# A change to a kernel

A Trainium2 kernel in raw Bass. Each change is traced through the code before it is run; then its result is given, and at the end why.

## The inputs

From the reference program:

~~~python
D_MODEL = 1024
BATCH = 1
SEQ = 512
DEPTH = 1
CHUNK = 64
N_BACK = 8
BAND = (N_BACK + 1) * CHUNK
N_HEADS = 8
HEAD_DIM = 64
ATTN_WIDTH = N_HEADS * HEAD_DIM
REL_CLIP = 256
SG_BLOCK = 128
SG_GROUPS = 4
SG_WIDTH = 512
SG_GROUP_DIM = SG_WIDTH // SG_GROUPS
IN_WIDTH = 3 * ATTN_WIDTH + 2 * SG_WIDTH + 2 * D_MODEL
N_EXPERTS = 32
TOP_K = 4
D_FF = D_MODEL
SWIGLU_LIMIT = 7.0
SWIGLU_ALPHA = 1.702
MOE_BLOCK = 128
EPS = 1e-6
kernel_name = "chunked_attn_gmlp_gated_moe_block"
_drawn_inputs = setup_inputs
def setup_inputs(seed: int = 0) -> dict:
    key = jax.random.key(seed)
    ks = jax.random.split(key, 24)
    f32 = jnp.float32
    def nrm(k, shape, scale):
        return jax.random.normal(k, shape, f32) * scale
    return {
        "x": nrm(ks[0], (BATCH, SEQ, D_MODEL), 1.0),
        "norm1_g": 1.0 + nrm(ks[1], (DEPTH, D_MODEL), 0.02),
        "w_in": nrm(ks[2], (DEPTH, D_MODEL, IN_WIDTH), D_MODEL ** -0.5),
        "q_norm_g": 1.0 + nrm(ks[3], (DEPTH, HEAD_DIM), 0.02),
        "k_norm_g": 1.0 + nrm(ks[4], (DEPTH, HEAD_DIM), 0.02),
        "rel_bias": nrm(ks[5], (DEPTH, N_HEADS, 2 * REL_CLIP + 1), 0.5),
        "sg_ln_g": 1.0 + nrm(ks[6], (DEPTH, SG_WIDTH), 0.02),
        "sg_ln_b": nrm(ks[7], (DEPTH, SG_WIDTH), 0.02),
        "sg_w": nrm(ks[8], (DEPTH, SG_GROUPS, SG_BLOCK, SG_BLOCK), SG_BLOCK ** -0.5),
        "sg_b": 1.0 + nrm(ks[9], (DEPTH, SG_GROUPS, SG_BLOCK), 0.02),
        "w_branch_a": nrm(ks[10], (DEPTH, ATTN_WIDTH, D_MODEL), ATTN_WIDTH ** -0.5),
        "w_branch_b": nrm(ks[11], (DEPTH, SG_WIDTH, D_MODEL), SG_WIDTH ** -0.5),
        "w_out": nrm(ks[12], (DEPTH, D_MODEL, D_MODEL), D_MODEL ** -0.5),
        "norm2_g": 1.0 + nrm(ks[13], (DEPTH, D_MODEL), 0.02),
        "router_w": nrm(ks[14], (DEPTH, D_MODEL, N_EXPERTS), D_MODEL ** -0.5),
        "router_b": nrm(ks[15], (DEPTH, N_EXPERTS), 0.01),
        "w_gate_up": nrm(ks[16], (DEPTH, N_EXPERTS, D_MODEL, 2 * D_FF), D_MODEL ** -0.5),
        "b_gate_up": nrm(ks[17], (DEPTH, N_EXPERTS, 2 * D_FF), 0.01),
        "w_down": nrm(ks[18], (DEPTH, N_EXPERTS, D_FF, D_MODEL), D_FF ** -0.5),
        "b_down": nrm(ks[19], (DEPTH, N_EXPERTS, D_MODEL), 0.01),
    }
def setup_inputs(seed=0):
    import zlib
    import numpy as np
    out = dict(_drawn_inputs(seed))
    spreads = {}
    factors = {'q_norm_g': 3.838,
     'k_norm_g': 4.602,
     'sg_ln_g': 2.678,
     'sg_ln_b': 8.988,
     'sg_b': 2.817,
     'b_gate_up': 8.0,
     'b_down': 8.0,
     'router_b': 3.766}
    for name, (base, spread) in spreads.items():
        noise = np.random.default_rng([zlib.crc32(name.encode()), seed]).standard_normal(out[name].shape)
        drawn = base * np.exp(spread * noise) if base else spread * noise
        out[name] = jnp.asarray(drawn.astype(out[name].dtype))
    for name, factor in factors.items():
        out[name] = (out[name] * factor).astype(out[name].dtype)
    return out
~~~

## The kernel

This version passes the check below. Parts that the changes do not touch are left out, as marked.

~~~python
from contextlib import ExitStack
import concourse.bass as bass
from concourse import mybir
ALU = mybir.AluOpType
ACT = mybir.ActivationFunctionType
AX_X = mybir.AxisListType.X
F32 = mybir.dt.float32
I32 = mybir.dt.int32
BF16 = mybir.dt.bfloat16
U32 = mybir.dt.uint32
P = 128
SLOTS = 12
CHUNK = 2048
QUEUE = 3
REG = 2048
NEG = -1e30
def block_kernel(nc, x, norm1_g, w_in, q_norm_g, k_norm_g, rel_bias, sg_ln_g, sg_ln_b, sg_w, sg_b,
                 w_branch_a, w_branch_b, w_out, norm2_g, router_w, router_b,
                 w_gate_up, b_gate_up, w_down, b_down, out):
    _, S, D = x.shape
    H, REL = rel_bias.shape[1:]
    DH = q_norm_g.shape[1]
    G = sg_w.shape[1]
    SGW = sg_ln_g.shape[1]
    AW = H * DH
    E = router_w.shape[2]
    FF = w_down.shape[2]
    TOPK = 4
    CLIP = (REL - 1) // 2
    LIMIT, ALPHA, EPS = 7.0, 1.702, 1e-6
    T = S // P
    KD = D // P
# ... lines 33 to 35 left out
    ROUNDS = {64: [(0, 0, 256), (0, 256, 256)], 96: [(0, 0, 512), (1, 0, 256)], 128: [(0, 0, 512), (0, 512, 512)]}
    EXTRA = S * TOPK // P - 1
    PAIRC = 256
    assert T == 4 and KD == 8 and FT == 8 and AW == 512 and SGW == 512 and DH == 64 and G == 4
    UNITS = 8 + 4 + 8 + 8 + 4
    U_BASE, B_BASE, A_BASE, O_BASE = 8, 12, 20, 28
# ... lines 42 to 51 left out
    for kind, base, col in (("b", B_BASE, gb0), ("a", A_BASE, ga0)):
# ... lines 53 to 82 left out
    with ExitStack() as ctx:
        def sb(name, shape, dt=F32):
            return ctx.enter_context(nc.sbuf_tensor(name, shape, dt))
        def sem(name):
            return ctx.enter_context(nc.semaphore(name))
        ring = sb("ring", [P, SLOTS, CHUNK])
        work = sb("work", [P, 13 * REG])
        def region(r, off, n):
            return work[:, r * REG + off:r * REG + off + n]
        xin = region(0, 0, 2 * REG).rearrange("p (t d) -> p t d", t=T)
        qk_rows = [region(r, 0, REG).rearrange("p (t n) -> p t n", t=T) for r in (0, 1)]
        merged = region(0, 0, 2 * REG).rearrange("p (m s) -> p m s", m=KD)
        hT = region(2, 0, 2 * REG).rearrange("p (k s) -> p k s", k=KD)
        x2 = region(2, 0, 2 * REG).rearrange("p (t d) -> p t d", t=T)
# ... lines 97 to 105 left out
        scratch = region(11, 0, 1024)
# ... lines 107 to 116 left out
        g2 = region(12, 0, 1024)
        rw = region(12, 1024, KD * E).rearrange("p (k e) -> p k e", k=KD)
        h2 = region(4, 0, 2 * REG).rearrange("p (t d) -> p t d", t=T)
# ... lines 120 to 129 stand in the diff
        prob = rt[:, 1120:1120 + TOPK * T].rearrange("p (t k) -> p t k", t=T)
        psum_t = rt[:, 1140:1140 + T]
        neg_t = rt[:, 1144:1144 + T]
        col_cnt = rt[0:E, 1150:1151]
        col_fl = rt[0:E, 1152:1155]
        col_nb = rt[0:E, 1156:1157]
        col_base = rt[0:E, 1158:1159]
        col_eb = rt[0:E, 1160:1162]
        col_code = rt[0:E, 1164:1165]
        oh_x = rt[0:E, 1170:1170 + 3 * (EXTRA + 1)].rearrange("p (b j) -> p b j", b=3)
# ... lines 140 to 152 left out
        wTe = region(6, 1024, 512)
        bd_rows = region(1, 0, 1024)
        ident = sb("ident", [P, P])
        ones = sb("ones", [P, P])
        before_m = sb("before_m", [P, P])
        rows = sb("rows", [P, P])
        colT = sb("colT", [P, 10 + KD])
        bguT = sb("bguT", [P, E * 2 * FT])
        eps = sb("eps", [P, 1])
        stat = sb("stat", [P, 16])
        rstd = sb("rstd", [P, 16])
        mean = sb("mean", [P, 8])
        smax = sb("smax", [P, 2])
        nmax = sb("nmax", [P, 2])
        ssum = sb("ssum", [P, 2])
        rsum = sb("rsum", [P, 2])
        pos = sb("pos", [P, T, E])
# ... lines 170 to 175 stand in the diff
        plan_i = sb("plan_i", [P, 6], I32)
        plan_w = sb("plan_w", [P, 6])
        tokn = sb("tokn", [P, T])
        table = sb("table", [1, 80], I32)
        N_AT, XE_AT, XB_AT, NX_AT = 0, E, E + EXTRA + 1, E + 2 * (EXTRA + 1)
        PJ = ctx.enter_context(nc.psum_tensor("PJ", [P, 2, 1024], F32))
        SBK = ctx.enter_context(nc.psum_tensor("SBK", [P, 2, 512], F32))
        TT = ctx.enter_context(nc.psum_tensor("TT", [P, 1024], F32))
        PT, PV = TT[:, 0:512], TT[:, 512:1024]
        YD = SBK[:, :, :].rearrange("p b n -> p (b n)")
        arrived = [sem(f"arrived{j}") for j in range(SLOTS)]
        x_in = [sem(f"x_in{t}") for t in range(T)]
        rows_in, gains_in, bias_in, sgw_in, rel_in_s, ln_in = (sem(n) for n in
            ("rows_in", "gains_in", "bias_in", "sgw_in", "rel_in_s", "ln_in"))
        rel_stored, relM_in, x_again, late_in = (sem(n) for n in ("rel_stored", "relM_in", "x_again", "late_in"))
        pool_made = sem("pool_made")
# ... lines 192 to 195 left out
        bias_turned, bias_ready = sem("bias_turned"), sem("bias_ready")
        sgw_turned, wT_ready = sem("sgw_turned"), sem("wT_ready")
        x_sq, x_std, xs_ready, x_turned, hT_ready = (sem(n) for n in
            ("x_sq", "x_std", "xs_ready", "x_turned", "hT_ready"))
        rel_ready = sem("rel_ready")
        unit_ready = sem("unit_ready")
        unit_free = [sem(f"unit_free{b}") for b in range(2)]
        qk_sq, qk_var, qk_std = sem("qk_sq"), sem("qk_var"), sem("qk_std")
        qk_turned, qk_ready, v_ready = sem("qk_turned"), sem("qk_ready"), sem("v_ready")
        vg_ready, vc_ready, vc_sq, v_var, v_std, vn_ready = (sem(n) for n in
            ("vg_ready", "vc_ready", "vc_sq", "v_var", "v_std", "vn_ready"))
        u_ready, mixed, sgu_ready = sem("u_ready"), sem("mixed"), sem("sgu_ready")
        scores_ready, smax_ready, exp_ready, probs_ready = (sem(n) for n in
            ("scores_ready", "smax_ready", "exp_ready", "probs_ready"))
# ... lines 210 to 223 stand in the diff
            ("gu_ready", "chunk_used", "gs_ready", "us_ready", "turned", "turned_read", "g_ready", "s_ready", "hh_ready"))
        yd_ready, y_ready, scattered = (sem(n) for n in ("yd_ready", "y_ready", "scattered"))
        plan_taken, first_used = sem("plan_taken"), sem("first_used")
        weights_turned, wTe_ready, bd_in, bias_added, biased = (sem(n) for n in
            ("weights_turned", "wTe_ready", "bd_in", "bias_added", "biased"))
        dve_chain, act_chain, pool_chain = sem("dve_chain"), sem("act_chain"), sem("pool_chain")
        def free_before(u):
            return u // 2
        def by_rows(eng, count, body):
            with eng.If(count < 65):
                body(64)
            with eng.Else():
                with eng.If(count < 97):
                    body(96)
                with eng.Else():
                    body(128)
                eng.nop()
# ... lines 241 to 246 left out
        def load(eng, at, most):
            return eng.value_load(table[0:1, bass.ds(at, 1)], min_val=0, max_val=most)
# ... lines 249 to 310 left out
        def _(pool):
            made = [0]
            def link(ins):
                made[0] += 1
                ins.then_inc(pool_made, 1)
                pool.wait_ge(pool_made, made[0])
# ... lines 317 to 331 left out
            nc.gpsimd.affine_select(out=sgw_rows, in_=sgw_rows, compare_op=ALU.is_ge, fill=0.0, base=0,
                                    pattern=[[0, G], [-1, P]], channel_multiplier=1).then_inc(sgw_masked, 1)
# ... lines 334 to 343 left out
            for table_, base, pattern in ((slots_128, 0, [[1, S]]), (slots_64, 0, [[0, 2], [1, 64]]),
                                          (slots_32, 64, [[0, 4], [1, 32]])):
                link(nc.gpsimd.iota(table_, pattern=pattern, base=base, channel_multiplier=0,
                                    allow_small_or_imprecise_dtypes=True))
            link(nc.gpsimd.memset(region(8, 1024, 1024), 0.0))
# ... lines 349 to 366 stand in the diff
                    for n_, (b, off) in enumerate(blocks):
                        nc.gpsimd.indirect_dma_start(
                            out=xg[:, off:off + D * b // P], out_offset=None, in_=folded(h2_rows, b),
# ... lines 370 to 372 left out
                if not first:
# ... lines 374 to 379 left out
            def scatter(n, item, first=False):
# ... lines 381 to 396 left out
                else:
                    by_rows(pool, n, go)
            gather(load(pool, N_AT, S), 0, first=True)
            gather(load(pool, N_AT + 1, S), 1)
            scatter(load(pool, N_AT, S), 0, first=True)
            with pool.Fori(1, E - 1) as i:
                n, nn = load(pool, i + N_AT, S), load(pool, i + (N_AT + 1), S)
# ... lines 404 to 409 stand in the diff
                    gather(None, b + E)
                    scatter(None, b + E)
                with pool.Else():
# ... lines 413 to 416 left out
        def _(act):
            made = [0]
            def link(ins):
                made[0] += 1
                ins.then_inc(act_chain, 1)
                act.wait_ge(act_chain, made[0])
            act.dma_start(rows[0:KD, :], norm1_g.rearrange("l (k p) -> (l k) p", p=P)).then_inc(rows_in, 16)
            for t in range(T):
                act.wait_ge(x_sq, t + 1)
                nc.scalar.activation(rstd[:, t:t + 1], stat[:, t:t + 1], ACT.Sqrt, bias=eps[:, 0:1],
                                     scale=1.0 / D).then_inc(x_std, 1)
# ... lines 428 to 476 left out
            def attend(s):
                if s < T * H:
# ... lines 479 to 482 left out
                    nc.scalar.activation(prow[:, a % 2, 0:n], srow[:, a % 2, 0:n], ACT.Exp,
                                         bias=nmax[:, a % 2:a % 2 + 1],
                                         accum_out=ssum[:, a % 2:a % 2 + 1]).then_inc(exp_ready, 1)
# ... lines 486 to 491 left out
                if s >= 3 and (s - 3) % 8 == 7:
                    hp = (s - 3) // 8
                    act.wait_ge(pv_done, 8 * (hp + 1))
                    nc.scalar.activation(qT[:, hp, :], PV, ACT.Copy).then_inc(attn_ready, 1)
            def open_gate(u):
                n = u - B_BASE
                act.wait_ge(unit_ready, u + 1)
                if n >= 2:
                    act.wait_ge(merged_ready, n - 1)
                nc.scalar.activation(gate[:, n % 2, :], PJ[:, u % 2, 0:512], ACT.Sigmoid).then_inc(gate_ready, 1)
            act.wait_ge(vn_ready, 2)
            for s in range(T * H + 3):
                attend(s)
                if s < T * H and s % 4 == 3:
# ... lines 506 to 529 stand in the diff
                        o = SIZES[size][blk][1] + c0
                        if n_ == 0:
                            act.wait_ge(gu_ready, item + 1)
                        nc.scalar.activation(gs[:, o:o + w], PJ[:, 0, o:o + w], ACT.Copy).then_inc(gs_ready, 1)
                return go
            def sigmoids(item):
                def go(size):
                    for n_, (blk, c0, w) in enumerate(ROUNDS[size]):
                        o = SIZES[size][blk][1] + c0
                        act.wait_ge(g_ready, item * 2 + (n_ + 1))
                        nc.scalar.activation(es[:, o:o + w], eg[:, o:o + w], ACT.Sigmoid, scale=ALPHA).then_inc(s_ready, 1)
                return go
            def turned_in(item):
                def go(size):
                    w = {64: 512, 96: 768, 128: 1024}[size]
                    act.wait_ge(xg_turned, item + 1)
                    nc.scalar.activation(xt[:, 0:w], YD[:, 0:w], ACT.Copy).then_inc(xT_ready, 1)
                return go
            def results(item):
                def go(size):
                    act.wait_ge(yd_ready, item + 1)
                    act.wait_ge(plan_taken, item + 1)
                    for n_, (b, off) in enumerate(SIZES[size]):
                        w = D * b // P
                        last = nc.scalar.activation(yrow[:, off:off + w], YD[:, off:off + w], ACT.Copy,
                                                    scale=plan_w[:, 4 + n_:5 + n_])
# ... lines 556 to 564 stand in the diff
                    by_rows(act, nn, turned_in(i + 1))
                by_rows(act, n, lambda size: (sigmoids(i)(size), results(i)(size)))
            item(0, n0, n1)
# ... lines 568 to 573 stand in the diff
                    for step in (turned_in, gate_rows, sigmoids, results):
                        step(b + E)(P)
                with act.Else():
                    act.nop()
        @block.vector
        def _(dve):
            made = [0]
            def link(ins):
                made[0] += 1
                ins.then_inc(dve_chain, 1)
                dve.wait_ge(dve_chain, made[0])
# ... lines 585 to 694 left out
            def merge(u):
                n, m = u - B_BASE, (u - B_BASE) % KD
                dve.wait_ge(gate_ready, n + 1)
                if n < KD:
                    nc.vector.tensor_tensor(merged[:, m, :], gate[:, n % 2, :], PJ[:, u % 2, 512:1024],
                                            ALU.mult).then_inc(unit_free[u % 2], 1)
                    dve.wait_ge(unit_free[u % 2], u // 2 + 1)
                    nc.vector.engine_nop().then_inc(merged_ready, 1)
                else:
                    dve.wait_ge(merged_ready, n)
                    nc.vector.tensor_tensor(gated, gate[:, n % 2, :], PJ[:, u % 2, 512:1024],
                                            ALU.mult).then_inc(unit_free[u % 2], 1)
                    dve.wait_ge(unit_free[u % 2], u // 2 + 1)
                    nc.vector.tensor_tensor(merged[:, m, :], merged[:, m, :], gated, ALU.add).then_inc(merged_ready, 1)
            for s in range(T * H + 1):
                attend(s)
                if s < T * H and s % 4 == 3:
# ... lines 712 to 798 stand in the diff
                    of_block = slots if slots is not None else {128: slots_128[:, 0:P], 64: slots_64, 32: slots_32}[b]
                    for t in range(T):
                        nc.vector.tensor_scalar(onehot[:, n_, t, :], of_block, pos[:, t, bass.ds(e, 1)], None,
                                                ALU.is_equal)
                nc.vector.tensor_copy(val_e[:, :, :], vals[:, :, bass.ds(e, 1), :].rearrange("p t o c -> p t (o c)")) \
# ... lines 804 to 806 left out
                nc.vector.tensor_reduce(plan_w[:, 0:2], found[:, :, 2:5], AX_X, ALU.add)
                nc.vector.tensor_reduce(tok_f[:], found[:, :, 0:2], AX_X, ALU.add).then_inc(dve_chain, 1)
                dve.wait_ge(dve_chain, base + at + 1)
                if size == P:
                    last = nc.vector.tensor_copy(plan_i[:, 0:1], tok_f[:, 0:1])
                else:
                    for n_, (b, _) in enumerate(blocks):
# ... lines 814 to 823 stand in the diff
                dve.wait_ge(dve_chain, base + at + 2)
            def take_plan(item, first=False):
                if not first:
# ... lines 827 to 829 left out
            def finish(e, item, base, at):
                def go(size):
                    c = at
                    def link_(ins):
# ... lines 834 to 836 left out
                        dve.wait_ge(dve_chain, base + c)
# ... lines 838 to 842 left out
                    for n_, (blk, c0, w) in enumerate(ROUNDS[size]):
                        b, off = SIZES[size][blk]
                        o, J = off + c0, P // b
# ... lines 846 to 848 left out
                        def bias(which):
# ... lines 850 to 856 left out
                        nc.vector.tensor_tensor(tiles(u), tiles(TT[:, u_at:u_at + w]), bias(1),
                                                ALU.add).then_inc(turned_read, 1)
# ... lines 859 to 861 left out
                        link_(nc.vector.scalar_tensor_tensor(u, u, 1.0, g, ALU.add, ALU.mult))
                        dve.wait_ge(s_ready, item * 2 + (n_ + 1))
                        nc.vector.tensor_tensor(h, u, s, ALU.mult).then_inc(hh_ready, 1)
# ... lines 865 to 875 stand in the diff
            with dve.Fori(1, E - 1) as i:
                base = i * STEP + B0
                n, nn = load(dve, i + N_AT, S), load(dve, i + (N_AT + 1), S)
                dve.wait_ge(plan_taken, i)
                dve.wait_ge(plan_ready, i + 1)
                shift_plan(base, 0)
# ... lines 882 to 886 left out
            base = (E - 1) * STEP + B0
# ... lines 888 to 909 left out
        def _(pe):
# ... lines 911 to 930 left out
            def by_tokens(u, lhs):
                if u < O_BASE + 2:
                    start_unit(u)
                else:
                    have(UNIT_CHUNK[u])
                    pe.wait_ge(x2_ready, u - O_BASE - 1)
                w = wchunk(UNIT_CHUNK[u], PAIRC)
                for t in range(T):
                    if u == 0:
                        pe.wait_ge(hT_ready, t + 1)
                    for k in range(KD):
                        last = mm(PJ[:, u % 2, t * PAIRC:(t + 1) * PAIRC], lhs[:, k, t * P:(t + 1) * P], w[:, k, :],
                                  start=(k == 0), stop=(k == KD - 1))
                last.then_inc(unit_ready, 1)
# ... lines 945 to 1049 left out
            for m in range(KD):
# ... lines 1051 to 1055 left out
                        attend(T * H + s)
                    pe.wait_ge(attn_ready, HP)
                else:
# ... lines 1059 to 1102 stand in the diff
                    for t in range(T):
                        last = mm(YD[:, VALS * n_:VALS * (n_ + 1)], onehot[:, n_, t, :], val_e[:, t, :], start=(t == 0),
                                  stop=(t == T - 1))
                last.then_inc(plan_there, 1)
            def turn_in(item):
                def go(size):
                    pe.wait_ge(gathered, item * 32 + 32)
                    for b, off in SIZES[size]:
                        for c in range(KD * b // P):
                            at = slice(off + c * P, off + (c + 1) * P)
                            last = nc.tensor.transpose(YD[:, at], xg[:, at], ident[:])
                    last.then_inc(xg_turned, 1)
                return go
            def arrived_in(j, item):
                pe.wait_ge(arrived[j], item * 16 + 16 * (SLOT_USES[j] + 1))
            def multiply(dst, lhs, b, off, tile, w, first, last_):
                J = P // b
# ... lines 1120 to 1130 left out
            def up(item, js):
                def go(size):
                    if js[0] == 0:
                        pe.wait_ge(xT_ready, item + 1)
                    for group in together(js, size):
                        for n_, (b, off) in enumerate(SIZES[size]):
                            for j in group:
                                if n_ == 0:
                                    arrived_in(j, item)
                                for w in range(2):
                                    last = multiply(PJ[:, w, :], xt, b, off, j, ring[:, j, w * FF:(w + 1) * FF],
                                                    j == 0, j == KD - 1)
                                if n_ == len(SIZES[size]) - 1:
                                    last.then_inc({0: first_used, KD - 1: gu_ready}.get(j, chunk_used), 1)
                return go
            def turn(item):
                def go(size):
                    for n_, (blk, c0, w) in enumerate(ROUNDS[size]):
                        o = SIZES[size][blk][1] + c0
                        pe.wait_ge(gs_ready, item * 2 + (n_ + 1))
                        pe.wait_ge(us_ready, item * 2 + (n_ + 1))
                        if n_ and size != 64:
                            pe.wait_ge(turned_read, item * 2 + n_)
                        for at, src in zip(turned_at(size, n_), (gs, us)):
                            for c in range(0, w, P):
                                last = nc.tensor.transpose(TT[:, at + c:at + c + P], src[:, o + c:o + c + P], ident[:])
                        last.then_inc(turned, 1)
                return go
            def down(item):
                def go(size):
                    waited = set()
                    for group in together(range(KD, SLOTS), size):
                        for n_, (b, off) in enumerate(SIZES[size]):
                            for j in group:
                                if n_ == 0:
                                    arrived_in(j, item)
                                for c in range(2):
                                    f = 2 * (j - KD) + c
                                    col = (f % (KD * b // P)) * P
                                    made = [k for k, (blk, c0, w) in enumerate(ROUNDS[size])
                                            if blk == n_ and c0 <= col < c0 + w][0]
                                    if made not in waited:
                                        pe.wait_ge(hh_ready, item * 2 + (made + 1))
                                        waited.add(made)
                                    last = multiply(YD, hh, b, off, f, ring[:, j, c * D:(c + 1) * D], f == 0, f == FT - 1)
# ... lines 1176 to 1186 stand in the diff
                    by_rows(pe, nn, turn_in(i + 1))
                by_rows(pe, n, turn(i))
                if nn is not None:
                    by_rows(pe, nn, up(i + 1, [0]))
                else:
                    pe.wait_ge(y_ready, i)
                by_rows(pe, n, down(i))
# ... lines 1194 to 1217 stand in the diff
                    pe.wait_ge(y_ready, b + E)
                    plan(b + E)
                    for step in (turn_in(b + E), up(b + E, list(range(KD))), turn(b + E), down(b + E)):
# ... lines 1221 to 1223 left out
_INS = ['x', 'norm1_g', 'w_in', 'q_norm_g', 'k_norm_g', 'rel_bias', 'sg_ln_g', 'sg_ln_b', 'sg_w', 'sg_b',
        'w_branch_a', 'w_branch_b', 'w_out', 'norm2_g', 'router_w', 'router_b',
# ... lines 1226 to 1242 left out
~~~

## The check

Each version is built for the chip and then run in the instruction-level simulator with its race detector on. The run must end, and the outputs must be finite and agree with the reference within bounds. A version can fail by a data race, a semaphore race, a deadlock, NaN or inf, wrong values, a read of memory that it has not written, or a refusal by the build. The simulator fills memory that was never written with NaN and refuses most reads of bytes that still belong to an earlier tile.

## Change 1, to the kernel above

~~~diff
--- before.py
+++ after.py
@@ -120,10 +120,11 @@
         h2T = region(6, 0, 2 * REG).rearrange("p (k s) -> p k s", k=KD)
         rt = region(0, 0, 2 * REG)
         TE = T * E
-        logits, chosen, weight, hit, before, place_a = (
-            rt[:, n * TE:(n + 1) * TE].rearrange("p (t e) -> p t e", t=T) for n in range(6))
-        rb_all = rt[:, 6 * TE:6 * TE + E]
-        iota_e = rt[:, 6 * TE + E:6 * TE + 2 * E]
+        logits, weight, hit, before, place_a = (
+            rt[:, n * TE:(n + 1) * TE].rearrange("p (t e) -> p t e", t=T) for n in range(5))
+        hits = rt[:, 1280:1280 + TOPK * TE].rearrange("p (t k e) -> p t k e", t=T, k=TOPK)
+        rb_all = region(8, 768, E)
+        iota_e = region(8, 768 + E, E)
         top = rt[:, 1024:1024 + 8 * T].rearrange("p (t k) -> p t k", t=T)
         top_i = rt[:, 1056:1056 + 8 * T].rearrange("p (t k) -> p t k", t=T).bitcast(U32)
         top_f = rt[:, 1088:1088 + 8 * T].rearrange("p (t k) -> p t k", t=T)
@@ -170,6 +171,9 @@
         VALS = 5
         vals = sb("vals", [P, T, E, VALS], BF16)
         val_e = sb("val_e", [P, T, VALS], BF16)
+        chosen = sb("chosen", [P, T, E], BF16)
+        ones_b = sb("ones_b", [P, P], BF16)
+        before_b = sb("before_b", [P, P], BF16)
         tok_f = sb("tok_f", [P, 2])
         tile_0 = sb("tile_0", [P, T])
         copy_no = sb("copy_no", [P, 2])
@@ -210,14 +214,14 @@
         probs_turned, pcol_ready, pv_done, attn_ready = (sem(n) for n in
             ("probs_turned", "pcol_ready", "pv_done", "attn_ready"))
         gate_ready, merged_ready = sem("gate_ready"), sem("merged_ready")
-        x2_ready, x2_sq, x2_var, x2_std, h2_ready = (sem(n) for n in
-            ("x2_ready", "x2_sq", "x2_var", "x2_std", "h2_ready"))
+        x2_ready, x2_sq, x2_var, x2_std, x2_rstd, h2_ready = (sem(n) for n in
+            ("x2_ready", "x2_sq", "x2_var", "x2_std", "x2_rstd", "h2_ready"))
         h2_stored, out_stored = sem("h2_stored"), sem("out_stored")
         h2_turned, h2T_ready, logits_ready = sem("h2_turned"), sem("h2T_ready"), sem("logits_ready")
         top_ready, top_exp, chosen_ready, counted = (sem(n) for n in
             ("top_ready", "top_exp", "chosen_ready", "counted"))
-        extra_cols, extra_base, extra_hot, extra_ready, routed = (sem(n) for n in
-            ("extra_cols", "extra_base", "extra_hot", "extra_ready", "routed"))
+        extra_cols, extra_base, extra_hot, extra_ready, routed, counts_there = (sem(n) for n in
+            ("extra_cols", "extra_base", "extra_hot", "extra_ready", "routed", "counts_there"))
         hot_ready, plan_there, plan_ready = sem("hot_ready"), sem("plan_there"), sem("plan_ready")
         gathered, xg_turned, xT_ready = sem("gathered"), sem("xg_turned"), sem("xT_ready")
         gu_ready, chunk_used, gs_ready, us_ready, turned, turned_read, g_ready, s_ready, hh_ready = (sem(n) for n in
@@ -349,18 +353,23 @@
             for j in range(4):
                 link(nc.gpsimd.memset(copy_no[32 * j:32 * j + 32, 0:1], float(j // 2)))
                 link(nc.gpsimd.memset(copy_no[32 * j:32 * j + 32, 1:2], float(j)))
+            link(nc.gpsimd.iota(iota_e, pattern=[[1, E]], base=0, channel_multiplier=0,
+                                allow_small_or_imprecise_dtypes=True))
             pool.dma_start(g2, norm2_g[0:1, :].to_broadcast([P, D])).then_inc(late_in, 16)
+            pool.dma_start(rb_all, router_b[0:1, :].to_broadcast([P, E])).then_inc(late_in, 16)
             pool.dma_start(rw, router_w[0].rearrange("(k p) e -> p k e", p=P)).then_inc(late_in, 16)
             pool.wait_ge(unit_ready, O_BASE)
             for t in range(T):
                 pool.dma_start(x2[:, t, :], x_rows[t * P:(t + 1) * P, :]).then_inc(x_again, 16)
             pool.wait_ge(unit_ready, UNITS)
-            link(nc.gpsimd.iota(iota_e, pattern=[[1, E]], base=0, channel_multiplier=0,
-                                allow_small_or_imprecise_dtypes=True))
-            pool.dma_start(rb_all, router_b[0:1, :].to_broadcast([P, E])).then_inc(late_in, 16)
             pool.dma_start(bd_rows[0:E, :], b_down[0]).then_inc(bd_in, 16)
+            pool.wait_ge(late_in, 48)
+            pool.wait_ge(x2_rstd, 1)
+            for t in range(T):
+                nc.gpsimd.scalar_tensor_tensor(h2[:, t, :], x2[:, t, :], rstd[:, t:t + 1], g2, ALU.mult,
+                                               ALU.mult).then_inc(h2_ready, 1)
             pool.wait_ge(h2_stored, 16 * T)
-            pool.wait_ge(routed, 1)
+            pool.wait_ge(counts_there, 1)
             def gather(n, item, first=False):
                 def go(size):
                     blocks = SIZES[size]
@@ -404,6 +413,7 @@
                 gather(nn, i + 1)
                 scatter(n, i)
             scatter(load(pool, N_AT + E - 1, S), E - 1)
+            pool.wait_ge(routed, 1)
             n_extra = load(pool, NX_AT, EXTRA)
             with pool.Fori(0, EXTRA) as b:
                 with pool.If(b < n_extra):
@@ -506,24 +516,19 @@
                     open_gate(B_BASE + s // 4)
             for m in range(KD):
                 open_gate(A_BASE + m)
-            act.wait_ge(merged_ready, 2 * KD)
-            act.wait_ge(x2_ready, 4)
-            for t in range(T):
-                if t:
-                    act.wait_ge(x2_sq, t)
-                nc.scalar.activation(scratch, x2[:, t, :], ACT.Square, accum_out=stat[:, t:t + 1]).then_inc(x2_sq, 1)
-            act.wait_ge(x2_sq, T)
-            nc.scalar.activation(rstd[:, 0:T], stat[:, 0:T], ACT.Sqrt, bias=eps[:, 0:1],
+            link(nc.scalar.activation(ssum[:, 0:1], eps[:, 0:1], ACT.Sqrt))
+            for k in range(KD):
+                act.wait_ge(h2_turned, k + 1)
+                nc.scalar.activation(h2T[:, k, :], SBK[:, k % 2, :], ACT.Copy,
+                                     scale=colT[:, KD + 2 + k:KD + 3 + k]).then_inc(h2T_ready, 1)
+            act.wait_ge(x2_var, 1)
+            nc.scalar.activation(rstd[:, 0:T], mean[:, 0:T], ACT.Sqrt, bias=eps[:, 0:1],
                                  scale=1.0 / D).then_inc(x2_std, 1)
-            for t in range(T):
-                act.wait_ge(h2_turned, t + 1)
-                nc.scalar.activation(h2T[:, :, t * P:(t + 1) * P],
-                                     PJ[:, t % 2, :].rearrange("p (k n) -> p k n", k=KD), ACT.Copy).then_inc(h2T_ready, 1)
             for t in range(T):
                 act.wait_ge(top_ready, 1)
                 nc.scalar.activation(prob[:, t, :], top[:, t, 0:TOPK], ACT.Exp, bias=neg_t[:, t:t + 1],
                                      accum_out=psum_t[:, t:t + 1]).then_inc(top_exp, 1)
-            act.wait_ge(routed, 1)
+            act.wait_ge(counts_there, 1)
             def gate_rows(item):
                 def go(size):
                     for n_, (blk, c0, w) in enumerate(ROUNDS[size]):
@@ -556,9 +561,9 @@
                     last.then_inc(y_ready, 1)
                 return go
             n0, n1 = load(act, N_AT, S), load(act, N_AT + 1, S)
+            act.wait_ge(weights_turned, 1)
+            nc.scalar.activation(wTe[0:E, :], TT[0:E, 0:512], ACT.Copy).then_inc(wTe_ready, 1)
             by_rows(act, n0, turned_in(0))
-            act.wait_ge(weights_turned, 1)
-            nc.scalar.activation(wTe[0:E, :], PJ[0:E, 0, 0:512], ACT.Copy).then_inc(wTe_ready, 1)
             def item(i, n, nn=None):
                 by_rows(act, n, gate_rows(i))
                 if nn is not None:
@@ -568,6 +573,7 @@
             with act.Fori(1, E - 1) as i:
                 item(i, load(act, i + N_AT, S), load(act, i + (N_AT + 1), S))
             item(E - 1, load(act, N_AT + E - 1, S))
+            act.wait_ge(routed, 1)
             n_extra = load(act, NX_AT, EXTRA)
             with act.Fori(0, EXTRA) as b:
                 with act.If(b < n_extra):
@@ -712,87 +718,68 @@
                     merge(B_BASE + s // 4)
             for m in range(KD):
                 merge(A_BASE + m)
+            be = [P, T, E]
+            dve.wait_ge(pool_made, 19)
+            link(nc.vector.tensor_copy(ones_b[:], ones[:]))
+            link(nc.vector.tensor_copy(before_b[:], before_m[:]))
+            link(nc.vector.tensor_copy(vals[:, :, :, 0], tile_0[:].unsqueeze(2).to_broadcast(be)))
+            link(nc.vector.tensor_copy(vals[:, :, :, 1], tokn[:, 0:1].unsqueeze(2).to_broadcast(be)))
             dve.wait_ge(x_again, 16 * T)
             for c in range(4):
                 u = O_BASE + c
                 dve.wait_ge(unit_ready, u + 1)
                 part = x2[:, :, c * PAIRC:(c + 1) * PAIRC]
                 nc.vector.tensor_tensor(part, part, t_major(PJ[:, u % 2, :]), ALU.add).then_inc(x2_ready, 1)
+                dve.wait_ge(x2_ready, c + 1)
+                if c:
+                    dve.wait_ge(x2_sq, c)
+                for t in range(T):
+                    sq = nc.vector.tensor_tensor_reduce(scratch[:, t * PAIRC:(t + 1) * PAIRC], part[:, t, :], part[:, t, :],
+                                                        1.0, 0.0, ALU.mult, ALU.add, stat[:, 4 * c + t:4 * c + t + 1])
+                sq.then_inc(x2_sq, 1)
+            dve.wait_ge(x2_sq, 4)
+            nc.vector.tensor_reduce(mean[:, 0:T], stat[:, 0:16].rearrange("p (c t) -> p t c", t=T), AX_X,
+                                    ALU.add).then_inc(x2_var, 1)
             dve.wait_ge(x2_std, 1)
-            link(nc.vector.reciprocal(rstd[:, 0:T], rstd[:, 0:T]))
+            nc.vector.reciprocal(rstd[:, 0:T], rstd[:, 0:T]).then_inc(x2_rstd, 1)
+            dve.wait_ge(x2_rstd, 1)
             dve.wait_ge(late_in, 48)
-            for t in range(T):
-                nc.vector.scalar_tensor_tensor(h2[:, t, :], x2[:, t, :], rstd[:, t:t + 1], g2, ALU.mult,
-                                               ALU.mult).then_inc(h2_ready, 1)
-            bc = [P, T, E]
             dve.wait_ge(logits_ready, 1)
-            link(nc.vector.tensor_tensor(logits, SBK[:, 0, 0:TE].rearrange("p (t e) -> p t e", t=T),
-                                         rb_all.unsqueeze(1).to_broadcast(bc), ALU.add))
+            link(nc.vector.tensor_tensor(logits, TT[:, 0:TE].rearrange("p (t e) -> p t e", t=T),
+                                         rstd[:, 0:T].unsqueeze(2).to_broadcast(be), ALU.mult))
+            link(nc.vector.tensor_tensor(logits, logits, rb_all.unsqueeze(1).to_broadcast(be), ALU.add))
             for t in range(T):
                 link(nc.vector.max(top[:, t, :], logits[:, t, :]))
                 link(nc.vector.max_index(top_i[:, t, :], top[:, t, :], logits[:, t, :]))
             link(nc.vector.tensor_scalar(neg_t, top[:, :, 0], -1.0, None, ALU.mult))
             nc.vector.tensor_copy(top_f, top_i).then_inc(top_ready, 1)
             dve.wait_ge(top_ready, 1)
-            dve.wait_ge(pool_made, 19)
-            for k in range(TOPK):
-                idx = top_f[:, :, k:k + 1].to_broadcast(bc)
-                ie = iota_e.unsqueeze(1).to_broadcast(bc)
-                if k == 0:
-                    link(nc.vector.tensor_tensor(chosen, ie, idx, ALU.is_equal))
-                else:
-                    link(nc.vector.tensor_tensor(hit, ie, idx, ALU.is_equal))
-                    link(nc.vector.tensor_tensor(chosen, chosen, hit, ALU.add))
-            nc.vector.engine_nop().then_inc(chosen_ready, 1)
+            all_ranks = [P, T, TOPK, E]
+            link(nc.vector.tensor_tensor(hits, iota_e.unsqueeze(1).unsqueeze(1).to_broadcast(all_ranks),
+                                         top_f[:, :, 0:TOPK].unsqueeze(3).to_broadcast(all_ranks), ALU.is_equal))
+            with nc.allow_low_precision("ones and zeros are exact in bf16"):
+                nc.vector.tensor_reduce(chosen[:, :, :], hits.rearrange("p t k e -> p t e k"), AX_X,
+                                        ALU.add).then_inc(chosen_ready, 1)
+            dve.wait_ge(chosen_ready, 1)
             dve.wait_ge(top_exp, T)
             link(nc.vector.reciprocal(psum_t, psum_t))
             link(nc.vector.tensor_tensor(prob, prob, psum_t.unsqueeze(2).to_broadcast([P, T, TOPK]), ALU.mult))
-            for k in range(TOPK):
-                idx = top_f[:, :, k:k + 1].to_broadcast(bc)
-                pk = prob[:, :, k:k + 1].to_broadcast(bc)
-                link(nc.vector.tensor_tensor(hit, ie, idx, ALU.is_equal))
-                if k == 0:
-                    link(nc.vector.tensor_tensor(weight, hit, pk, ALU.mult))
-                else:
-                    link(nc.vector.tensor_tensor(hit, hit, pk, ALU.mult))
-                    link(nc.vector.tensor_tensor(weight, weight, hit, ALU.add))
-            link(nc.vector.tensor_copy(vals[:, :, :, 0], tile_0[:].unsqueeze(2).to_broadcast(bc)))
-            link(nc.vector.tensor_copy(vals[:, :, :, 1], tokn[:, 0:1].unsqueeze(2).to_broadcast(bc)))
+            link(nc.vector.tensor_tensor(hits, hits, prob.unsqueeze(3).to_broadcast(all_ranks), ALU.mult))
+            link(nc.vector.tensor_reduce(weight, hits.rearrange("p t k e -> p t e k"), AX_X, ALU.add))
             link(nc.vector.tensor_copy(vals[:, :, :, 2], weight))
             link(nc.vector.tensor_tensor(hit, weight, vals[:, :, :, 2], ALU.subtract))
             link(nc.vector.tensor_copy(vals[:, :, :, 3], hit))
-            link(nc.vector.tensor_tensor(hit, hit, vals[:, :, :, 3], ALU.subtract))
-            link(nc.vector.tensor_copy(vals[:, :, :, 4], hit))
+            link(nc.vector.tensor_tensor(vals[:, :, :, 4], hit, vals[:, :, :, 3], ALU.subtract))
             dve.wait_ge(counted, 1)
-            link(nc.vector.tensor_copy(before, SBK[:, 1, 0:TE].rearrange("p (t e) -> p t e", t=T)))
-            link(nc.vector.tensor_tensor(place_a, tokn[:].unsqueeze(2).to_broadcast(bc), before, ALU.subtract))
-            link(nc.vector.tensor_tensor(place_a, place_a,
-                                         SBK[:, 1, TE:TE + E].unsqueeze(1).to_broadcast(bc), ALU.add))
-            link(nc.vector.tensor_tensor(before, before, place_a, ALU.subtract))
-            link(nc.vector.tensor_tensor(before, before, chosen, ALU.mult))
+            link(nc.vector.tensor_tensor(place_a, tokn[:].unsqueeze(2).to_broadcast(be),
+                                         SBK[:, 1, TE:TE + E].unsqueeze(1).to_broadcast(be), ALU.add))
+            earlier = SBK[:, 1, 0:TE].rearrange("p (t e) -> p t e", t=T)
+            link(nc.vector.tensor_tensor(place_a, place_a, earlier, ALU.subtract))
+            link(nc.vector.tensor_tensor(before, earlier, place_a, ALU.subtract))
+            link(nc.vector.tensor_tensor(before, before, chosen[:, :, :], ALU.mult))
             link(nc.vector.tensor_tensor(pos[:, :, :], before, place_a, ALU.add))
-            link(nc.vector.tensor_copy(table[0:1, 0:E], SBK[0:1, 1, TE:TE + E]))
-            link(nc.vector.tensor_copy(col_cnt, SBK[0:E, 1, TE + E:TE + E + 1]))
-            for b in range(3):
-                link(nc.vector.tensor_scalar(col_fl[:, b:b + 1], col_cnt, float((b + 1) * P), None, ALU.is_gt))
-            link(nc.vector.tensor_reduce(col_nb, col_fl, AX_X, ALU.add))
-            link(nc.vector.memset(col_eb[:, 0:2], 0.0))
-            nc.vector.tensor_copy(col_eb[:, 0:1], tokn[0:E, 0:1]).then_inc(extra_cols, 1)
-            dve.wait_ge(extra_base, 1)
-            link(nc.vector.tensor_copy(col_base, SBK[0:E, 0, 0:1]))
-            for b in range(3):
-                link(nc.vector.tensor_scalar(col_code, col_base, float(b), None, ALU.add))
-                link(nc.vector.tensor_scalar(oh_x[:, b, :], iota_e[0:E, 0:EXTRA + 1], col_code, col_fl[:, b:b + 1],
-                                             ALU.is_equal, ALU.mult))
-            link(nc.vector.memset(col_eb[:, 1:2], 1.0))
-            nc.vector.engine_nop().then_inc(extra_hot, 1)
-            dve.wait_ge(extra_ready, 1)
-            J = EXTRA + 1
-            link(nc.vector.tensor_copy(table[0:1, XE_AT:XE_AT + J], SBK[0:1, 0, 16:16 + J]))
-            link(nc.vector.tensor_copy(table[0:1, XB_AT:XB_AT + J], SBK[0:1, 0, 32:32 + J]))
-            nc.vector.tensor_copy(table[0:1, NX_AT:NX_AT + 1], SBK[0:1, 0, 48:49]).then_inc(routed, 1)
-            dve.wait_ge(routed, 1)
-            BASE = made[0]
+            nc.vector.tensor_copy(table[0:1, 0:E], SBK[0:1, 1, TE:TE + E]).then_inc(counts_there, 1)
+            dve.wait_ge(counts_there, 1)
             def plan(e, size, item, base, at, slots=None):
                 blocks = SIZES[size]
                 for n_, (b, _) in enumerate(blocks):
@@ -814,10 +801,30 @@
                         last = nc.vector.tensor_scalar(plan_i[:, n_:n_ + 1], tok_f[:, n_:n_ + 1], float(P // b),
                                                        copy_no[:, n_:n_ + 1], ALU.mult, ALU.add)
                 last.then_inc(plan_ready, 1)
-            by_rows(dve, load(dve, N_AT, S), lambda size: plan(0, size, 0, BASE, 0))
-            for t in range(T):
-                dve.wait_ge(bias_added, t + 1)
-                nc.vector.tensor_tensor(x2[:, t, :], x2[:, t, :], PJ[:, t % 2, :], ALU.add).then_inc(biased, 1)
+            PLAN_0 = made[0]
+            by_rows(dve, load(dve, N_AT, S), lambda size: plan(0, size, 0, PLAN_0, 0))
+            made[0] += 1
+            link(nc.vector.tensor_copy(col_cnt, SBK[0:E, 1, TE + E:TE + E + 1]))
+            for b in range(3):
+                link(nc.vector.tensor_scalar(col_fl[:, b:b + 1], col_cnt, float((b + 1) * P), None, ALU.is_gt))
+            link(nc.vector.tensor_reduce(col_nb, col_fl, AX_X, ALU.add))
+            link(nc.vector.memset(col_eb[:, 0:2], 0.0))
+            nc.vector.tensor_copy(col_eb[:, 0:1], tokn[0:E, 0:1]).then_inc(extra_cols, 1)
+            dve.wait_ge(extra_base, 1)
+            link(nc.vector.tensor_copy(col_base, TT[0:E, 512:513]))
+            for b in range(3):
+                link(nc.vector.tensor_scalar(col_code, col_base, float(b), None, ALU.add))
+                link(nc.vector.tensor_scalar(oh_x[:, b, :], iota_e[0:E, 0:EXTRA + 1], col_code, col_fl[:, b:b + 1],
+                                             ALU.is_equal, ALU.mult))
+            link(nc.vector.memset(col_eb[:, 1:2], 1.0))
+            nc.vector.engine_nop().then_inc(extra_hot, 1)
+            dve.wait_ge(extra_ready, 1)
+            J = EXTRA + 1
+            link(nc.vector.tensor_copy(table[0:1, XE_AT:XE_AT + J], TT[0:1, 528:528 + J]))
+            link(nc.vector.tensor_copy(table[0:1, XB_AT:XB_AT + J], TT[0:1, 544:544 + J]))
+            nc.vector.tensor_copy(table[0:1, NX_AT:NX_AT + 1], TT[0:1, 560:561]).then_inc(routed, 1)
+            dve.wait_ge(routed, 1)
+            BASE = made[0]
             def shift_plan(base, at):
                 nc.vector.tensor_copy(plan_w[:, 2:4], plan_w[:, 0:2]).then_inc(dve_chain, 1)
                 nc.vector.tensor_copy(plan_i[:, 2:4], plan_i[:, 0:2]).then_inc(dve_chain, 1)
@@ -865,11 +872,14 @@
                     assert c - at == 6
                 return go
             n0 = load(dve, N_AT, S)
-            B0 = BASE + 1
+            B0 = BASE
             dve.wait_ge(plan_ready, 1)
             shift_plan(B0, 0)
             dve.wait_ge(gathered, 32)
             by_rows(dve, load(dve, N_AT + 1, S), lambda size: plan(1, size, 1, B0, 2))
+            for t in range(T):
+                dve.wait_ge(bias_added, t + 1)
+                nc.vector.tensor_tensor(x2[:, t, :], x2[:, t, :], TT[:, :], ALU.add).then_inc(biased, 1)
             by_rows(dve, n0, finish(0, 0, B0, 3))
             take_plan(0, first=True)
             STEP = 9
@@ -1059,44 +1069,45 @@
                     by_features(u, m, range(KD))
                 branch(u, "a", m, range(4), qT).then_inc(unit_ready, 1)
             pe.wait_ge(merged_ready, 2 * KD)
-            for c in range(4):
-                by_tokens(O_BASE + c, merged)
-            pe.wait_ge(x2_ready, 4)
-            for t in range(T):
-                pe.wait_ge(h2_ready, t + 1)
-                if t >= 2:
-                    pe.wait_ge(h2T_ready, t - 1)
-                for k in range(KD):
-                    last = nc.tensor.transpose(PJ[:, t % 2, k * P:(k + 1) * P], h2[:, t, k * P:(k + 1) * P], ident[:])
-                last.then_inc(h2_turned, 1)
+            def turn_x2(c):
+                pe.wait_ge(x2_ready, c + 1)
+                for k in (2 * c, 2 * c + 1):
+                    if k >= 2:
+                        pe.wait_ge(h2T_ready, k - 1)
+                    for t in range(T):
+                        last = nc.tensor.transpose(SBK[:, k % 2, t * P:(t + 1) * P], x2[:, t, k * P:(k + 1) * P], ident[:])
+                    last.then_inc(h2_turned, 1)
+            def route(c):
+                for k in (2 * c, 2 * c + 1):
+                    pe.wait_ge(h2T_ready, k + 1)
+                    for t in range(T):
+                        last = mm(TT[:, t * E:(t + 1) * E], h2T[:, k, t * P:(t + 1) * P], rw[:, k, :],
+                                  start=(k == 0), stop=(k == KD - 1))
+                return last
+            by_tokens(O_BASE, merged)
+            by_tokens(O_BASE + 1, merged)
+            turn_x2(0)
+            by_tokens(O_BASE + 2, merged)
             pe.wait_ge(late_in, 48)
-            for t in range(T):
-                pe.wait_ge(h2T_ready, t + 1)
-                for k in range(KD):
-                    last = mm(SBK[:, 0, t * E:(t + 1) * E], h2T[:, k, t * P:(t + 1) * P], rw[:, k, :],
-                              start=(k == 0), stop=(k == KD - 1))
-            last.then_inc(logits_ready, 1)
+            route(0)
+            turn_x2(1)
+            by_tokens(O_BASE + 3, merged)
+            route(1)
+            turn_x2(2)
+            route(2)
+            turn_x2(3)
+            route(3).then_inc(logits_ready, 1)
             pe.wait_ge(chosen_ready, 1)
             for t in range(T):
                 for s in range(t + 1):
-                    mm(SBK[:, 1, t * E:(t + 1) * E], before_m[:] if s == t else ones[:], chosen[:, s, :],
+                    mm(SBK[:, 1, t * E:(t + 1) * E], before_b[:] if s == t else ones_b[:], chosen[:, s, :],
                        start=(s == 0), stop=(s == t))
             for t in range(T):
-                mm(SBK[:, 1, TE:TE + E], ones[:], chosen[:, t, :], start=(t == 0), stop=(t == T - 1))
-            for t in range(T):
-                last = mm(SBK[0:E, 1, TE + E:TE + E + 1], chosen[:, t, :], ones[:, 0:1], start=(t == 0), stop=(t == T - 1))
+                mm(SBK[:, 1, TE:TE + E], ones_b[:], chosen[:, t, :], start=(t == 0), stop=(t == T - 1))
+            for t in range(T):
+                last = mm(SBK[0:E, 1, TE + E:TE + E + 1], chosen[:, t, :], ones_b[:, 0:1], start=(t == 0), stop=(t == T - 1))
             last.then_inc(counted, 1)
-            pe.wait_ge(extra_cols, 1)
-            mm(SBK[0:E, 0, 0:1], before_m[0:E, 0:E], col_nb, start=True, stop=True).then_inc(extra_base, 1)
-            pe.wait_ge(extra_hot, 1)
-            J = EXTRA + 1
-            for b in range(3):
-                mm(SBK[0:1, 0, 16:16 + J], col_eb[:, 0:1], oh_x[:, b, :], start=(b == 0), stop=(b == 2))
-            for b in range(3):
-                for again in range(b + 1):
-                    mm(SBK[0:1, 0, 32:32 + J], col_eb[:, 1:2], oh_x[:, b, :], start=(b == 0), stop=(b == 2 and again == b))
-            mm(SBK[0:1, 0, 48:49], col_eb[:, 1:2], col_nb, start=True, stop=True).then_inc(extra_ready, 1)
-            pe.wait_ge(routed, 1)
+            pe.wait_ge(counts_there, 1)
             def plan(item):
                 pe.wait_ge(hot_ready, item + 1)
                 for n_ in range(2):
@@ -1176,11 +1187,10 @@
                                 if n_ == len(SIZES[size]) - 1:
                                     last.then_inc(yd_ready if j == SLOTS - 1 else chunk_used, 1)
                 return go
-            def item(i, n, nn=None, first=False):
+            def item(i, n, nn=None):
                 by_rows(pe, n, up(i, [1]))
                 if nn is not None:
-                    if not first:
-                        pe.wait_ge(y_ready, i)
+                    pe.wait_ge(y_ready, i)
                     plan(i + 1)
                 by_rows(pe, n, up(i, [2, 3, 4, 5, 6, 7]))
                 if nn is not None:
@@ -1194,24 +1204,43 @@
             n0, n1 = load(pe, N_AT, S), load(pe, N_AT + 1, S)
             plan(0)
             for t in range(T):
-                last = nc.tensor.transpose(PJ[0:E, 0, t * P:(t + 1) * P], weight[:, t, :], ident[:])
+                last = nc.tensor.transpose(TT[0:E, t * P:(t + 1) * P], weight[:, t, :], ident[:])
             last.then_inc(weights_turned, 1)
+            pe.wait_ge(extra_cols, 1)
+            mm(TT[0:E, 512:513], before_m[0:E, 0:E], col_nb, start=True, stop=True).then_inc(extra_base, 1)
+            pe.wait_ge(extra_hot, 1)
+            J = EXTRA + 1
+            for b in range(3):
+                mm(TT[0:1, 528:528 + J], col_eb[:, 0:1], oh_x[:, b, :], start=(b == 0), stop=(b == 2))
+            for b in range(3):
+                for again in range(b + 1):
+                    mm(TT[0:1, 544:544 + J], col_eb[:, 1:2], oh_x[:, b, :], start=(b == 0), stop=(b == 2 and again == b))
+            mm(TT[0:1, 560:561], col_eb[:, 1:2], col_nb, start=True, stop=True).then_inc(extra_ready, 1)
             by_rows(pe, n0, turn_in(0))
+            by_rows(pe, n0, up(0, [0]))
+            by_rows(pe, n0, up(0, [1]))
+            plan(1)
+            pe.wait_ge(routed, 1)
             pe.wait_ge(wTe_ready, 1)
             pe.wait_ge(bd_in, 16)
             for t in range(T):
-                if t >= 2:
-                    pe.wait_ge(biased, t - 1)
+                by_rows(pe, n0, up(0, [2 + t]))
+                if t:
+                    pe.wait_ge(biased, t)
                 for c in range(2):
-                    last = mm(PJ[:, t % 2, c * 512:(c + 1) * 512], wTe[0:E, t * P:(t + 1) * P],
+                    last = mm(TT[:, c * 512:(c + 1) * 512], wTe[0:E, t * P:(t + 1) * P],
                               bd_rows[0:E, c * 512:(c + 1) * 512], start=True, stop=True)
                 last.then_inc(bias_added, 1)
+            by_rows(pe, n0, up(0, [6, 7]))
+            by_rows(pe, n1, turn_in(1))
             pe.wait_ge(biased, T)
-            by_rows(pe, n0, up(0, [0]))
-            item(0, n0, n1, first=True)
+            by_rows(pe, n0, turn(0))
+            by_rows(pe, n1, up(1, [0]))
+            by_rows(pe, n0, down(0))
             with pe.Fori(1, E - 1) as i:
                 item(i, load(pe, i + N_AT, S), load(pe, i + (N_AT + 1), S))
             item(E - 1, load(pe, N_AT + E - 1, S))
+            pe.wait_ge(routed, 1)
             n_extra = load(pe, NX_AT, EXTRA)
             with pe.Fori(0, EXTRA) as b:
                 with pe.If(b < n_extra):
~~~

### Trace

1. The diff in its order, with T=4, E=32, TE=128, KD=8.
 - Layout: `chosen` leaves `rt`; `hits` takes rt columns 1280–1791; `rb_all` and `iota_e` move to region 8, columns 768–831.
 - New bf16 `chosen`, `ones_b`, `before_b`; new semaphores `x2_rstd`, `counts_there`.
 - Pool: `iota_e` and the router bias load come earlier; Pool now makes h2; it waits `counts_there`, and `routed` before the extras.
 - ACT: a Sqrt into `ssum`; h2T copied per feature block from SBK with a `colT` scale; Sqrt from `mean`; wTe from TT; `routed` waited later.
 - DVE: squares and sums, logits from TT, selection through `hits`, extras bookkeeping after plan 0, bias add from TT.
 - PE: `turn_x2` and `route` interleaved with the output units; counts in bf16; extras in TT bank 1; bias product in TT; item 0 unrolled.

2. Layout. Five tables end at 640. `hits` ends at 1792, above `oh_x`, which ends at 1170+48=1218, and below `bd_rows` at 2048. `rt` overlaps `merged`, but its first write follows `logits_ready`, which PE raises after unit 31 has read `merged`. The lines placing the slot tables in region 8 are left out. They need 512+128+128=768 columns if packed from 0, which fits 768 as the next free column. Nothing printed contradicts it.

3. Pool. `late_in` still totals 48, now with all three loads issued before `pool.wait_ge(unit_ready, O_BASE)`. Does PE's `late_in` wait between units 30 and 31 hang? No: none of the three now waits for `UNITS`. The iota moves while the number of links stays the same, so `pool_made` 19 still covers it. h2 waits `x2_rstd`, whose DVE reciprocal follows every x2 add. `rstd` and `g2` are written by then.

4. Squares. At c=0..3, `stat` columns are 4c..4c+3, ending at 15 of 16. `scratch` takes 4×256=1024 columns. `x2_sq` steps 1..4 with `dve.wait_ge(x2_sq, c)` before reuse. The reduce regroups "(c t) -> t c", giving one sum per token tile in `mean[:, 0:T]`. ACT scales by 1/D and DVE inverts. The arithmetic is right.

5. `ssum` is overwritten by ACT. Could DVE still read it for attention? `open_gate` at n=15 waits `merged_ready` 14, and DVE issues those A merges after its whole attend loop. The old readers are finished.

6. `colT` is [P, 18], and `KD + 2 + k` runs 10..17, exactly in bounds. Which lines fill columns 10–17 is left out; the verdict does not rest on them.

7. `turn_x2`: c=0 handles k=0,1 from x2 columns 0–255, which is part 0; c=3 handles k=6,7. SBK bank k%2 is reused at k=2 after `h2T_ready` 1, and at k=7 after `h2T_ready` 6. ACT and PE never hold one bank together. Unit 30 waits `x2_ready` 1 and unit 31 waits 2, both supplied by DVE adds of units 28 and 29. No cycle appears.

8. `route(c)`, run by hand. The lines are `for k in (2 * c, 2 * c + 1):`, then `for t in range(T):`, then `mm(TT[:, t * E:(t + 1) * E], ..., start=(k == 0), stop=(k == KD - 1))`. Outputs are columns 0–31, 32–63, 64–95, 96–127 of TT, all fp32, so 512 bytes within the first 2 KiB bank, on all 128 partitions. The removed code had t outside and k inside, finishing each group before the next began. Now four groups are open together. Does each keep its partial sum?

9. The Trainium skill's page "PSUM — Partial Sum Buffer" states that a first matmul clears the written-bits of the whole 2 KiB bank over the quadrants it writes, not only of its own columns. A later matmul without that flag overwrites where the bit is clear.
 - k=0: t=0 writes and sets bits of 0–31. t=1 starts, clears the bank's bits and sets 32–63. t=2 clears and sets 64–95. t=3 clears and sets 96–127. Only t=3 keeps its bits.
 - k=1: t=0, t=1 and t=2 find clear bits and overwrite, losing their k=0 products. t=3 accumulates.
 - k=2..7 (middle and last trips): all bits are set, so every group adds.
 The result is right for token tile 3. For tiles 0, 1 and 2, features 0–127 are missing from the logits.

10. Does any line restore them? DVE's next step multiplies TT[:, 0:TE] by `rstd` and adds `rb_all`. No memset, repeat of k=0 or second product is printed. Bank 0 was not pre-zeroed, and zeroing would not help while the start flags stand. The loss happens on every schedule because PE matmuls complete in order. The values are finite, since the overwritten cells hold valid products.

11. Effect. One eighth of the 1024-long dot product is gone for 384 of 512 tokens. Router weights have scale D^-0.5 and normalized x has unit size, so the logit error has a standard deviation near sqrt(1/8), about 0.35, against logits near 1. Top-4 membership and softmax weights change for many tokens, so whole expert outputs change.

12. Selection. `hits` compares iota against four indices per token; the sum over k gives 0/1, exact in bf16. PE count groups in SBK bank 1 are each finished before the next starts, so they lack the defect of step 8. `earlier` and the totals stay in that bank until DVE's `col_cnt` copy; plan 0 writes only bank 0, columns 0–9.

13. Extras. PE waits `extra_cols`, hence the `col_cnt` copy, before turn_in(0) overwrites SBK. TT bank 0 holds transposed weights read by ACT; columns 512–560 are bank 1, read by DVE. Different banks, so no collision. The bias products wait `routed` and `wTe_ready` before writing both banks, and `biased` t between tiles.

14. Chain counts. plan 0 makes one `dve_chain` increment, recorded by `made[0] += 1`. `B0 = BASE` then counts it, replacing `BASE + 1`. Plan 1 on DVE precedes the bias adds, and PE's `plan(1)` precedes its bias products, so neither engine waits on the other in a circle. `turn_in(1)` follows `xT_ready` 1, so ACT has already read YD.

15. Weighing. No build refusal, race or hang follows from the printed lines. The certain fault is the interleaved accumulation groups of `route` sharing one bank with separate start flags. The forecast is finite output with wrong routing, failing the comparison.

Verdict before the run: it gives wrong values (chance of passing: 6 in 100).

### Result

The version was refused by the build.

~~~text
ValueError: I-552: Engine Pool is invalid for TensorScalarPtr instruction. Must be DVE. A scalar_tensor_tensor runs only on the Vector engine (DVE), and the compiler refuses the program. Use nc.vector.scalar_tensor_tensor
  line 1269, in kernel: block_kernel(nc, *args)
  line 314, in block_kernel: @block.gpsimd
  line 369, in _: nc.gpsimd.scalar_tensor_tensor(h2[:, t, :], x2[:, t, :], rstd[:, t:t + 1], g2, ALU.mult,
~~~

## Why change 1 failed

Another version passed the same check. Against the failing version:

~~~diff
--- before.py
+++ after.py
@@ -366,8 +366,8 @@
             pool.wait_ge(late_in, 48)
             pool.wait_ge(x2_rstd, 1)
             for t in range(T):
-                nc.gpsimd.scalar_tensor_tensor(h2[:, t, :], x2[:, t, :], rstd[:, t:t + 1], g2, ALU.mult,
-                                               ALU.mult).then_inc(h2_ready, 1)
+                link(nc.gpsimd.tensor_scalar(h2[:, t, :], x2[:, t, :], rstd[:, t:t + 1], None, ALU.mult))
+                nc.gpsimd.tensor_tensor(h2[:, t, :], h2[:, t, :], g2, ALU.mult).then_inc(h2_ready, 1)
             pool.wait_ge(h2_stored, 16 * T)
             pool.wait_ge(counts_there, 1)
             def gather(n, item, first=False):
@@ -1082,7 +1082,7 @@
                     pe.wait_ge(h2T_ready, k + 1)
                     for t in range(T):
                         last = mm(TT[:, t * E:(t + 1) * E], h2T[:, k, t * P:(t + 1) * P], rw[:, k, :],
-                                  start=(k == 0), stop=(k == KD - 1))
+                                  start=(k == 0 and t == 0), stop=(k == KD - 1 and t == T - 1))
                 return last
             by_tokens(O_BASE, merged)
             by_tokens(O_BASE + 1, merged)
~~~

The change moves the h2 computation from the Vector engine to Pool. The old DVE lines `nc.vector.scalar_tensor_tensor(h2[:, t, :], x2[:, t, :], rstd[:, t:t + 1], g2, ALU.mult, ALU.mult)` become `nc.gpsimd.scalar_tensor_tensor(...)` with the same operands. The build refused this call for its engine. It becomes a TensorScalarPtr instruction, and the message says "Engine Pool is invalid for TensorScalarPtr instruction. Must be DVE." The refusal comes before any simulation.

The deciding rule comes from the message. In the kernel before the change, the call stood on `nc.vector`, the engine the message demands.

The first hunk of the repair cures this. It splits the product into `nc.gpsimd.tensor_scalar` by `rstd`, held by `link`, then `nc.gpsimd.tensor_tensor` by `g2`, which gives the same product in instructions that the build accepted on Pool.

The other hunk changes the flags in `route` to `start=(k == 0 and t == 0)`. It has nothing to do with the message. It fits the PSUM rule on written-bits: one bank clear, after which the other groups' first products find clear bits and overwrite. What the failing version's separate flags would have produced was not run.

On a chip. The build refuses this version, so no program exists and nothing reaches a chip.

The trace in hindsight. Step 3 went wrong. It treats Pool's new h2 only as ordering: "h2 waits `x2_rstd`, whose DVE reciprocal follows every x2 add. `rstd` and `g2` are written by then." It assumed that Pool may issue `scalar_tensor_tensor`. Step 15 then claimed "No build refusal", although no step had checked the instruction against its engine. The diff shows the move plainly: the same call is removed from `nc.vector` and added on `nc.gpsimd`, while the call kept in `finish` stands on `nc.vector`. That made the engine's legality a question to ask; the message's rule answers it.

Steps 8 to 11 name a second fault, the four open groups in one TT bank. The passing version does not have it, since its second hunk leaves a single start per bank. The arithmetic of step 9 follows the PSUM page, but the outcome was not run. Even if right, it ranks after a refusal by the build, which is met first. Step 15's forecast of finite output and the verdict of wrong values therefore named an outcome that the check did not report.

To carry over. When a change moves an instruction from the Vector engine to Pool, check that Pool may issue that instruction at all before tracing its waits; `scalar_tensor_tensor` is accepted only on the Vector engine.
